# A change to a kernel

A Trainium2 kernel in Tile. Each change is traced through the code before it is run; then its result is given, and at the end why.

## The inputs

From the reference program:

~~~python
D_MODEL = 1024
BATCH = 1
SEQ = 256
DEPTH = 2
GRID_W = 64
HEAD_DIM = 64
ROPE_THETA = 10000.0
NEG_INF = -1e30
LN_EPS = 1e-5
A_HEADS = 8
A_KV_HEADS = 2
A_WINDOW = 128
A_BLOCK = 128
B_HEADS = 8
B_KH = 8
B_KW = 16
B_QW = 16
C_HEADS = 4
C_VDIM = 2 * HEAD_DIM
C_BLOCK = 128
D_WIDTH = 512
D_BLOCKS = 8
D_CONV = 4
LRU_C = 8.0
N_BRANCH = 4
BRANCH_W = 512
PEER_HEADS = 8
PEER_KEYS = 128
PEER_N = PEER_KEYS * PEER_KEYS
PEER_QDIM = 256
PEER_TOPK = 16
PEER_CHUNK = 128
ALPHA = (2.0 * DEPTH) ** 0.25
BETA = (8.0 * DEPTH) ** -0.25
A_Q = A_HEADS * HEAD_DIM
A_KV = A_KV_HEADS * HEAD_DIM
B_QKV = B_HEADS * HEAD_DIM
C_QK = C_HEADS * 2 * HEAD_DIM
C_V = C_HEADS * C_VDIM
GATE_COLS = N_BRANCH * D_MODEL
IN_SPLITS = (A_Q, A_KV, A_KV, B_QKV, B_QKV, B_QKV, C_QK, C_QK, C_V, D_WIDTH, D_WIDTH, GATE_COLS)
IN_COLS = A_Q + 2 * A_KV + 3 * B_QKV + 2 * C_QK + C_V + 2 * D_WIDTH + GATE_COLS
kernel_name = 'hybrid_gated_encoder'
~~~

The reference program's inputs, by name, type and shape:

~~~text
x: float32 [1, 256, 1024]
c: float32 [1, 1024]
w_ada: float32 [2, 1024, 6144]
b_ada: float32 [2, 6144]
w_in: float32 [2, 1024, 8960]
b_gate: float32 [2, 4096]
a_sink: float32 [2, 8]
b_rpb: float32 [2, 8, 15, 31]
c_lambda: float32 [2, 4, 64]
c_norm_g: float32 [2, 512]
d_conv_w: float32 [2, 4, 512]
d_conv_b: float32 [2, 512]
d_wa: float32 [2, 2, 8, 64, 64]
d_ba: float32 [2, 2, 512]
d_wx: float32 [2, 2, 8, 64, 64]
d_bx: float32 [2, 2, 512]
d_lam: float32 [2, 2, 512]
w_branch: float32 [2, 4, 512, 1024]
w_out: float32 [2, 1024, 1024]
ln_g: float32 [2, 2, 1024]
ln_b: float32 [2, 2, 1024]
p_wq: float32 [2, 1024, 2048]
p_subkeys: float32 [2, 8, 2, 128, 128]
p_u: float32 [2, 16384, 1024]
p_v: float32 [2, 16384, 1024]
~~~

## The kernel

This version passes the check below. Parts that the changes do not touch are left out, as marked.

~~~python
import math
from collections import deque
from contextlib import ExitStack
from itertools import cycle
import numpy as np
import concourse.bass as bass
import concourse.tile as tile
from concourse import mybir
F32 = mybir.dt.float32
F32R = mybir.dt.float32r
BF = mybir.dt.bfloat16
F16 = mybir.dt.float16
I32 = mybir.dt.int32
U32 = mybir.dt.uint32
AF = mybir.ActivationFunctionType
OP = mybir.AluOpType
AX = mybir.AxisListType.X
DEPTH, T, D = 2, 256, 1024
NC8 = 8
ALPHA = (2.0 * DEPTH) ** 0.25
EPS = 1e-5
NEG = -1e30
NAREA = 3
NCAND = 4 * 16 + 12 * 4
LATE = 320 + DEPTH * 384
VLAST = 3
GSCALE = 4096.0
P_BADA, P_BG, P_LNG, P_LNB = 0, 96, 160, 192
P_NG, P_CW, P_CB, P_BA, P_BX, P_LAM = 224, 232, 264, 272, 288, 304
NPRM = 320
C_ID, C_PERM, C_IOTA, C_COS, C_SIN, C_MA, C_MB = 0, 128, 256, 384, 640, 896, 1152
NCST = 1216
AQ, AK, AV, BQ, BK, BV, CQ, CK, CV, DX, DG, GATE = 0, 4, 5, 6, 10, 14, 18, 22, 26, 30, 34, 38
ADA = [n for m in range(8) for n in (8 + m, m)] + list(range(16, 48))
class Background:
    def __init__(self, width):
        self.active, self.pending = [None] * width, deque()
    def add(self, make):
        self.pending.append(make)
    def step(self, lane):
        if self.active[lane] is None:
            if not self.pending:
                return None
            self.active[lane] = self.pending.popleft()(lane)
        try:
            return next(self.active[lane])
        except StopIteration:
            self.active[lane] = None
            return 0.0
    def round(self):
        return any([self.step(i) is not None for i in range(len(self.active))])
    def run(self, budget):
        while budget > 0:
            c = self.step(0)
            if c is None:
                return 0.0
            budget -= c
        return -budget
class InOrder:
    def __init__(self, tc, engine):
        self.tc, self.engine = tc, engine
    def __getattr__(self, name):
        f = getattr(self.engine, name)
        return lambda *a, **k: self.tc.keep_in_program_order(f(*a, **k))
class Job:
    def __init__(self, src=None, mm=None, post=None, func=None, pre=None):
        self.src, self.mm, self.post, self.func, self.pre = src, mm, post, func, pre
        self.ready, self.hooks, self.area, self.split = False, [], False, None
def hybrid_encoder(tc, A, stop=None, dump=None):
    nc = tc.nc
    es = ExitStack()
    with es:
        pass
        pp = es.enter_context(tc.tile_pool(name="persist", bufs=1))
        big = es.enter_context(tc.tile_pool(name="big", bufs=1))
        hp = es.enter_context(tc.tile_pool(name="hp", bufs=1))
        st = es.enter_context(tc.tile_pool(name="stream", bufs=2))
        wk = es.enter_context(tc.tile_pool(name="work", bufs=2))
        dr = es.enter_context(tc.tile_pool(name="dram", bufs=1, space=bass.MemoryType.DRAM))
        ps = es.enter_context(tc.tile_pool(name="psum", bufs=1, space=bass.MemoryType.PSUM))
        _body(tc, nc, A, pp, big, hp, st, wk, ps, dr, stop, dump)
def _body(tc, nc, A, pp, big, hp, st, wk, ps, dr, stop, dump):
    V, S, PE = nc.vector, nc.scalar, nc.tensor
    VB, SB = InOrder(tc, V), InOrder(tc, S)
    def bank(k, shape, dt=F32, name="bk"):
        return ps.tile(shape, dt, name=f"{name}{k}", tag=f"k{k}")
    prm = pp.tile([128, NPRM], F32, name="prm")
    nc.sync.dma_start(prm, A["prm"])
    xd = dr.tile([128, NC8, T], F32, name="xd")
    mods = [pp.tile([128, 48], F32, name=f"mods{l}") for l in range(DEPTH)]
    sink = pp.tile([128, 16], F32, name="sink")
    lam = pp.tile([128, DEPTH], F32, name="lamv")
    cst = pp.tile([128, 896], F32, name="cst")
    ident, perm, iota = (cst[:, o:o + 128] for o in (C_ID, C_PERM, C_IOTA))
    cos, sin = cst[:, C_COS:C_COS + T], cst[:, C_SIN:C_SIN + T]
    mska = pp.tile([128, 2, 128], BF, name="mska")
    mskb = pp.tile([128, 64], BF, name="mskb")
    idbf = pp.tile([128, 128], BF, name="idbf")
    iota16 = pp.tile([128, 128], F16, name="iota16")
    ones = pp.tile([128, 1], F32, name="ones")
    sp2 = pp.tile([128, 16], F32, name="sp2")
    spn = pp.tile([128, 16], F32, name="spn")
    hba = pp.tile([128, 32], F32, name="hba")
    hbg = pp.tile([128, 64], F32, name="hbg")
    fold = pp.tile([128, 2, 2, NC8], F32, name="fold")
    opsc = pp.tile([128, NC8], F32, name="opsc")
    state = {"left": [], "leaving": []}
    def make_cact(parts=(0, 1)):
        if 0 in parts:
            one = wk.tile([1, 128], F32, name="onerow", tag="t1k", bufs=5)
            V.memset(one, 1.0)
            state["crow"] = one, []
            for k in range(2):
                c = wk.tile([1, 512], F32, name="crow", tag=f"e{k}", bufs=1)
                th = wk.tile([1, 512], F32, name="silu", tag="pts", bufs=2)
                S.dma_start(c, A["c"][:, k * 512:(k + 1) * 512])
                S.activation(th, c, AF.Tanh, scale=0.5)
                V.scalar_tensor_tensor(c, th, 1.0, c, op0=OP.add, op1=OP.mult)
                state["crow"][1].append(c)
        if 1 in parts:
            one, cs = state["crow"]
            cact = wk.tile([128, D], F32, name="cact", tag="cx", bufs=1)
            for k in range(2):
                p = bank(4 + k, [128, 512], name="cb")
                PE.matmul(p, one, cs[k], start=True, stop=True)
                S.activation(cact[:, k * 512:(k + 1) * 512], p, AF.Copy, scale=0.5)
            state["cact"] = cact
    make_cact()
    def late_setup():
        nc.sync.dma_start(cst, A["cst"][:, :896])
        late = state["raws"][:, NAREA * D:]
        tmp = late[:, :320]
        nc.sync.dma_start(tmp, A["cst"][:, 896:])
        for t, n in ((sink, "a_sink"),):
            nc.sync.dma_start(t, bass.AP(tensor=A[n].tensor, offset=A[n].offset, ap=[[0, 128], [1, 16]]))
        V.tensor_copy(mska, tmp[:, :256].rearrange("p (a b) -> p a b", a=2))
        V.tensor_copy(mskb, tmp[:, 256:])
        V.tensor_copy(idbf, ident)
        V.tensor_copy(iota16, iota)
        V.memset(ones, 1.0)
        V.tensor_scalar(hba, prm[:, P_BA:P_BA + 32], 0.5, None, op0=OP.mult)
        V.tensor_scalar(hbg, prm[:, P_BG:P_BG + 64], 0.5, None, op0=OP.mult)
        lt = late[:, 320:320 + DEPTH * 256].rearrange("p (l a b d) -> p l a b d", l=DEPTH, a=2, b=2)
        nc.sync.dma_start(lt.rearrange("p l a b d -> p (l a b d)"),
                          bass.AP(tensor=A["c_lambda"].tensor, offset=A["c_lambda"].offset, ap=[[0, 128], [1, DEPTH * 256]]))
        d2 = late[:, 320 + DEPTH * 256:].rearrange("p (a d) -> p a d", d=64)
        V.tensor_tensor(d2, lt.rearrange("p l a b d -> p (l a) b d")[:, :, 0], lt.rearrange("p l a b d -> p (l a) b d")[:, :, 1], op=OP.mult)
        s4 = wk.tile([128, DEPTH, 2], F32, name="lams", tag="tiny")
        V.tensor_reduce(s4.rearrange("p l a -> p (l a)"), d2, AX, OP.add)
        e4 = wk.tile([128, DEPTH, 2], F32, name="lame", tag="tiny")
        S.activation(e4, s4, AF.Exp)
        for l in range(DEPTH):
            V.tensor_tensor(lam[:, l:l + 1], e4[:, l, 0:1], e4[:, l, 1:2], op=OP.subtract)
            V.tensor_scalar(lam[:, l:l + 1], lam[:, l:l + 1], 0.8 - 0.6 * math.exp(-0.3 * l), None, op0=OP.add)
        lm = prm[:, P_LAM:P_LAM + 16]
        w = wk.tile([128, 6, 16], F32, name="sp", tag="tiny")
        V.tensor_scalar(w[:, 0], lm, -1.0, None, op0=OP.mult)
        V.tensor_tensor(w[:, 1], w[:, 0], lm, op=OP.min)
        S.activation(w[:, 1], w[:, 1], AF.Exp)
        V.tensor_scalar(w[:, 2], w[:, 1], 2.0, None, op0=OP.add)
        V.reciprocal(w[:, 3], w[:, 2])
        V.tensor_tensor(w[:, 2], w[:, 1], w[:, 3], op=OP.mult)
        V.tensor_tensor(w[:, 3], w[:, 2], w[:, 2], op=OP.mult)
        V.tensor_scalar(w[:, 4], w[:, 3], 2.0 / 19, 2.0 / 17, op0=OP.mult, op1=OP.add)
        for k in (15, 13, 11, 9, 7, 5, 3, 1):
            V.tensor_tensor(w[:, 4], w[:, 4], w[:, 3], op=OP.mult)
            V.tensor_scalar(w[:, 4], w[:, 4], 2.0 / k, None, op0=OP.add)
        V.tensor_tensor(w[:, 4], w[:, 4], w[:, 2], op=OP.mult)
        V.scalar_tensor_tensor(w[:, 5], w[:, 0], 0.0, w[:, 4], op0=OP.max, op1=OP.add)
        V.tensor_scalar(sp2, w[:, 5], 2.0, None, op0=OP.mult)
        V.tensor_scalar(spn, w[:, 5], -4.0, None, op0=OP.mult)
    bgs = dict(attn=Background(2), tail=Background(1), lru=Background(1), small=Background(1), topk=Background(1))
    def drain():
        drain_small()
        drain_small()
        while any([b.round() for b in bgs.values()]):
            pass
    def drained(b):
        while b.round():
            pass
    def drain_small():
        for make in state["left"]:
            bgs["small"].add(make)
        state["left"], state["leaving"] = state["leaving"], []
        drained(bgs["small"])
    def split_hi(hi, src, scale=1.0):
        return S.activation(hi, src, AF.Copy, scale=scale)
    def split_lo(lo, src, hi):
        return V.tensor_tensor(lo, src, hi.bitcast(F32), op=OP.subtract)
    def prod(out, whi, wlo, xhi, xlo, n, start=True, stop=True):
        for c in range(n):
            PE.matmul(out, wlo(c), xhi(c), start=start and c == 0, stop=False)
            PE.matmul(out, whi(c), xlo(c), start=False, stop=False)
            PE.matmul(out, whi(c), xhi(c), start=False, stop=stop and c == n - 1)
    def ada_load(l, i, buf, k=None):
        if k is None:
            nc.sync.dma_start(buf.rearrange("p a b -> p (a b)"), A["w_ada"][l, i])
        else:
            with behind(state["load"]):
                nc.sync.dma_start(buf[:, k], A["w_ada"][l, i, :, k * D:(k + 1) * D])
    def ada_sum(l, i, buf, ks=(0, 1)):
        for k in ks:
            n = ADA[2 * i + k]
            V.tensor_tensor_reduce(out=buf[:, k], in0=buf[:, k], in1=state["cact"], scale=1.0,
                                   scalar=prm[:, P_BADA + 48 * l + n:P_BADA + 48 * l + n + 1],
                                   op0=OP.mult, op1=OP.add, accum_out=mods[l][:, n:n + 1])
    def mains(ks):
        state["banks"] = cycle(ks)
    def main_bank(shape, name):
        return bank(next(state["banks"]), shape, name=name)
    def new_chunks(name):
        return big.tile([128, 8, T], F32, name=name, tag="gB2")
    def new_areas(tag, more=0):
        state["areas"] = big.tile([128, NAREA, 2, NC8, 128], F32R, name="areas", tag="gB0")
        state["raws"] = big.tile([128, NAREA * D + more], F32, name="raws", tag=tag)
    def area_load(i, j):
        nc.sync.dma_start(state["raws"][:, i * D:(i + 1) * D], j.src)
    def area_split(i, j):
        raw = state["raws"][:, i * D:(i + 1) * D].rearrange("p (c m) -> p c m", c=NC8)
        j.split = state["areas"][:, i, 0], state["areas"][:, i, 1]
        split_hi(j.split[0], raw)
        split_lo(j.split[1], raw, j.split[0])
    def behind(*ins):
        es = ExitStack()
        for i in ins:
            es.enter_context(tc.issue_after(i.ins))
        return es
    def new_h():
        hi = hp.tile([128, NC8, T], F32R, name="hhi", tag="hhi")
        lo = hp.tile([128, NC8, T], F32R, name="hlo", tag="hlo")
        return hi, lo
    def stats(r, m, direct):
        if m == 0:
            state["ss"] = wk.tile([128, 2, T], F32, name="lnss", tag="pts", bufs=2)
            state["rs"] = [r]
            S.activation(state["ss"][:, 1], r, AF.Square)
            return
        ss = state["ss"]
        sq = wk.tile([128, T], F32, name="sq", tag="t1k", bufs=5)
        S.activation(sq, r, AF.Square)
        if m < NC8 - direct:
            V.tensor_tensor(ss[:, 0], state["rs"][0], r, op=OP.add)
            state["rs"] = [ss[:, 0]]
        else:
            state["rs"].append(r)
        state["stats_end"] = V.tensor_tensor(ss[:, 1], ss[:, 1], sq, op=OP.add)
    def rsqrt(y, hv):
        w = wk.tile([128, 2, 2], F32, name="newton", tag="newton")
        V.tensor_scalar(w[:, 0].bitcast(I32), hv.bitcast(I32), -0.5, float(0x5f3759df - 2 ** 31 - 2 ** 22), op0=OP.mult, op1=OP.add)
        for k in range(3):
            for t in range(2):
                V.scalar_tensor_tensor(w[:, 1, t:t + 1], w[:, 0, t:t + 1], w[:, 0, t:t + 1], hv[:, t:t + 1], op0=OP.mult, op1=OP.mult)
            V.scalar_tensor_tensor(w[:, 0] if k < 2 else y, w[:, 1], 1.5, w[:, 0], op0=OP.subtract, op1=OP.mult)
    def bcast_col(out, col):
        PE.transpose(out, col.to_broadcast([128, 128]), ident)
    def norm(r, emit):
        with behind(state["stats_end"]):
            split_los(split_his(nsplit + 1 + sum(j.area for j in srcs[nsplit:nsplit + NAREA])))
        stp = bank(7, [128, 2, 2], name="lnst")
        for i, xs in enumerate((state["rs"], [state["ss"][:, 1]])):
            for k, x in enumerate(xs):
                for t in range(2):
                    PE.matmul(stp[:, i, t:t + 1], x[:, t * 128:(t + 1) * 128], ones, start=i == k == t == 0, stop=k == len(xs) - 1,
                              skip_group_check=True)
        w = wk.tile([128, 4, 2], F32, name="lnw", tag="lnw")
        V.tensor_scalar(w[:, 0], stp[:, 0], -1.0 / D, None, op0=OP.mult)
        V.tensor_scalar(w[:, 1], stp[:, 1], 1.0 / D, EPS, op0=OP.mult, op1=OP.add)
        for t in range(2):
            V.scalar_tensor_tensor(w[:, 2, t:t + 1], w[:, 0, t:t + 1], w[:, 0, t:t + 1], w[:, 1, t:t + 1], op0=OP.mult, op1=OP.subtract)
        V.tensor_scalar(w[:, 3], w[:, 2], -0.5, EPS / 2, op0=OP.mult, op1=OP.max)
        rs = wk.tile([128, 2, 2], F32, name="rs", tag="rs")
        rsqrt(rs[:, 0], w[:, 3])
        V.tensor_tensor(rs[:, 1], w[:, 0], rs[:, 0], op=OP.mult)
        b = [bank(6 + i, [128, T], name="lnb") for i in range(2)]
        for i in range(2):
            for t in range(2):
                bcast_col(b[i][:, t * 128:(t + 1) * 128], rs[:, i, t:t + 1])
        for ms in ((0,), (1, 2), (3, 4), (5, 6), (7,)):
            for i, op in enumerate((OP.mult, OP.add)):
                for m in ms:
                    V.tensor_tensor(r[:, m], r[:, m], b[i], op=op)
            for m in ms:
                emit(m)
    def norm_to_h(r, hi, lo, sc, sh, g, b):
        V.tensor_scalar(fold[:, 1, 0], g, ALPHA, None, op0=OP.mult)
        V.tensor_scalar(fold[:, 1, 1], b, ALPHA, None, op0=OP.mult)
        V.tensor_scalar(opsc, sc, 1.0, None, op0=OP.add)
# ... lines 288 to 291 left out
        def emit(m):
            h = wk.tile([128, T], F32, name="hf", tag="t1k", bufs=5)
            S.activation(h, r[:, m], AF.Identity, scale=fold[:, 0, 0, m:m + 1], bias=fold[:, 0, 1, m:m + 1])
            marks["hi"] = split_hi(hi[:, m], h)
            marks["lo"] = split_lo(lo[:, m], h, hi[:, m])
# ... lines 297 to 303 left out
    def areas_of(js, before, n):
        for i, j in enumerate(js[:NAREA]):
            j.area = True
            before[n].hooks.append(lambda i=i, j=j: area_load(i, j))
            before[n + 1 + i].hooks.append(lambda i=i, j=j: area_split(i, j))
    def start_chunk(m):
        ada_sum(0, m, state["ada"][:, m])
        if m == 0:
            state["h"] = new_h()
        hi, lo = state["h"]
        x = state["x"][:, m]
        V.tensor_scalar(opsc[:, m:m + 1], mods[0][:, 8 + m:9 + m], 1.0, None, op0=OP.add)
        h = wk.tile([128, T], F32, name="hf", tag="t1k", bufs=5)
        S.activation(h, x, AF.Identity, scale=opsc[:, m:m + 1], bias=mods[0][:, m:m + 1])
        split_hi(hi[:, m], h)
        split_lo(lo[:, m], h, hi[:, m])
    def start_x():
# ... lines 321 to 324 left out
        state["ada"] = big.tile([128, 8, 2, D], F32, name="ada0", tag="gA")
# ... lines 326 to 332 left out
    def start_end():
        x = state["x"]
        S.activation(x, x, AF.Copy, scale=ALPHA)
        S.dma_start(xd, x)
    def layer(l):
        pv = lambda o, w=1: prm[:, o:o + w]
        def mix_begin():
            m = big.tile([128, 64, T], F32, name="mixA", tag="gA")
            state["m"] = m
            state["bh"] = (big.tile([128, 24, T], F32R, name="mixB0", tag="gB0"), big.tile([128, 8, T], F32R, name="mixB2", tag="gB2"))
            mains((0, 1, 5))
            mf = m.rearrange("p a b -> p (a b)")
            state["wblk"] = mf[:, 55 * 256:63 * 256].rearrange("p (k j) -> p k j", k=16)
            nc.sync.dma_start(state["wblk"], A["d_w"][l])
            state["dxp"] = mf[:, 34 * 256:34 * 256 + 4 * 260].rearrange("p (c t) -> p c t", c=4)
            V.memset(state["dxp"][:, :, 0:2], 0.0)
            V.memset(state["dxp"][:, :, 258:259], 0.0)
        def w_in_job(n, post):
            def mm(hi, lo):
                out = main_bank([128, T], name="main")
                state["out"] = out
                xh, xl = state["h"]
                prod(out, lambda c: hi[:, c], lambda c: lo[:, c], lambda c: xh[:, c], lambda c: xl[:, c], NC8)
                return out
            return Job(src=A["w_in"][l, n], mm=mm, post=post)
        def rope_post(n, slot, scale):
            def post(out):
                raw = wk.tile([128, T], F32, name="ropex", tag="t1k", bufs=5)
                S.activation(raw, out, AF.Copy, scale=scale)
                def gen(lane):
                    yield 0.0
                    rot = bank(2, [128, T], name="rot")
                    PE.matmul(rot, perm, raw, start=True, stop=True)
                    dst = state["m"][:, slot]
                    V.tensor_tensor(dst, raw, cos, op=OP.mult)
                    t2 = wk.tile([128, T], F32, name="ropet", tag="t1k", bufs=5)
                    V.tensor_tensor(t2, rot, sin, op=OP.mult)
                    V.tensor_tensor(dst, dst, t2, op=OP.add)
                state["leaving"].append(gen)
            return post
        def copy_post(slot, scale=1.0):
            def post(out):
                S.activation(state["m"][:, slot], out, AF.Copy, scale=scale)
            return post
        def v_post(dst):
            def post(out):
                raw = wk.tile([128, T], F32, name="vx", tag="t1k", bufs=5)
                S.activation(raw, out, AF.Copy)
                def gen(lane):
                    yield 0.0
                    p = bank(2, [128, 2, 128], name="vt")
                    for t in range(2):
                        PE.transpose(p[:, t], raw[:, t * 128:(t + 1) * 128], ident)
                    V.tensor_copy(dst(), p)
                state["leaving"].append(gen)
            return post
        def vdst(slot, n, k):
            def f():
                v = state["m"][:, slot:slot + n].rearrange("p a b -> p (a b)").rearrange("p (t e) -> p t e", t=2)
                return v[:, :, k * 128:(k + 1) * 128]
            return f
        def vtok(slot, n):
            return state["m"][:, slot:slot + n].rearrange("p a b -> p (a b)").rearrange("p (t e) -> p t e", t=2)
        def bchunk(a, k):
            k = 16 * a + k
            return state["bh"][0][:, k] if k < 24 else state["bh"][1][:, k - 24]
        def bsplit(src, k):
            split_hi(bchunk(0, k), src)
            split_lo(bchunk(1, k), src, bchunk(0, k))
        def to_keys(e, lane):
            pt = bank(3 + lane, [128, 2, T], name="pt")
            for t in range(2):
                for kc in range(2):
                    PE.transpose(pt[:, kc, t * 128:(t + 1) * 128], e[:, t, kc * 128:(kc + 1) * 128], ident)
            S.activation(e, pt, AF.Copy)
            return e
        def e_tile(lane, g):
            if lane == 0:
                return wk.tile([128, 2, T], F32, name="e", tag=f"e{g}", bufs=1)
            return wk.tile([128, 2, T], F32, name="e", tag="pts", bufs=2)
        def scores(s, q, k, pb, mask):
            for t in range(2):
                PE.matmul(s[:, t], q[pb:pb + 64, t * 128:(t + 1) * 128], k[pb:pb + 64], start=True, stop=mask is None)
                if mask is not None:
                    mask(s, t)
        def mask_a(s, t):
            PE.matmul(s[:, t, 128 * (1 - t):128 * (2 - t)], idbf, mska[:, t], start=False, stop=True)
        def mask_b(s, t):
            PE.matmul(s[:, t].rearrange("p (a b) -> p a b", a=4), idbf, mskb[:, None, :].to_broadcast([128, 4, 64]), start=False, stop=True)
        def pair(lane, branch, c):
# ... lines 423 to 425 left out
            for g in range(2):
# ... lines 427 to 437 left out
                w = wk.tile([128, 5, 2], F32, name="aw", tag=f"aw{lane}", bufs=2)
                e = e_tile(lane, g)
                if branch == 0:
                    V.tensor_reduce(w[:, 0], s, AX, OP.max)
                    V.tensor_scalar(w[:, 1], w[:, 0], sink[:, 8 * l + h:8 * l + h + 1], -1.0, op0=OP.max, op1=OP.mult)
                    for t in range(2):
                        S.activation(e[:, t], s[:, t], AF.Exp, bias=w[:, 1, t:t + 1], accum_out=w[:, 2, t:t + 1])
                    S.activation(w[:, 3], w[:, 1], AF.Exp, bias=sink[:, 8 * l + h:8 * l + h + 1])
                else:
                    for t in range(2):
                        V.tensor_tensor_reduce(out=e[:, t], in0=s[:, t], in1=state["bias"][:, t, h], scale=1.0, scalar=-3e38,
                                               op0=OP.add, op1=OP.max, accum_out=w[:, 0, t:t + 1])
                    V.tensor_scalar(w[:, 1], w[:, 0], -1.0, None, op0=OP.mult)
                    for t in range(2):
                        S.activation(e[:, t], e[:, t], AF.Exp, bias=w[:, 1, t:t + 1], accum_out=w[:, 2, t:t + 1])
                yield 1.0
                if branch == 0:
                    V.tensor_tensor(w[:, 2], w[:, 2], w[:, 3], op=OP.add)
                V.reciprocal(w[:, 4], w[:, 2])
                for t in range(2):
                    V.tensor_scalar(e[:, t], e[:, t], w[:, 4, t:t + 1], None, op0=OP.mult)
                yield 0.6
                yield 0.0
                pts.append(to_keys(e, lane))
                yield 0.9
            for kc in range(2):
                for g in range(2):
                    PE.matmul(o[64 * g:64 * g + 64], vsl[g](kc), pts[g][:, kc], start=kc == 0, stop=kc == 1)
            bsplit(o, 4 * branch + c)
        def load_bias():
            b = state["m"][:, 39:55].rearrange("p a b -> p (a b)").rearrange("p (t h k) -> p t h k", h=8, t=2)
            state["bias"] = b
            for t in range(2):
                nc.sync.dma_start(b[:, t].rearrange("p h k -> p (h k)"), A["rpb"][l, t])
        def head_c(lane, c):
            m = state["m"]
            e = []
            w = wk.tile([128, 2, 5, 2], F32, name="cw", tag="cw", bufs=2)
            for g in range(2):
                s = bank(3 + g, [128, 2, T], name="s")
                scores(s, m[:, 13 + c], m[:, 17 + c], 64 * g, None)
                V.tensor_reduce(w[:, g, 0], s, AX, OP.max)
                V.tensor_scalar(w[:, g, 1], w[:, g, 0], -1.0, None, op0=OP.mult)
                e.append(e_tile(c % 2, g))
                for t in range(2):
                    S.activation(e[g][:, t], s[:, t], AF.Exp, bias=w[:, g, 1, t:t + 1], accum_out=w[:, g, 2, t:t + 1])
            yield 1.8
            V.reciprocal(w[:, :, 4], w[:, :, 2])
            V.tensor_scalar(w[:, 1, 4], w[:, 1, 4], lam[:, l:l + 1], -1.0, op0=OP.mult, op1=OP.mult)
            for t in range(2):
                V.tensor_scalar(e[1][:, t], e[1][:, t], w[:, 1, 4, t:t + 1], None, op0=OP.mult)
                V.scalar_tensor_tensor(e[0][:, t], e[0][:, t], w[:, 0, 4, t:t + 1], e[1][:, t], op0=OP.mult, op1=OP.add)
# ... lines 490 to 492 left out
            def tail(lane):
                yield 0.0
                o = bank(6 + c % 2, [128, T], name="oc")
                for kc in range(2):
                    PE.matmul(o, vtok(26, 4)[:, kc, 128 * c:128 * c + 128], pts[:, kc], start=kc == 0, stop=kc == 1)
                od = m[:, 13 + c]
                S.activation(od, o, AF.Copy)
                sq = wk.tile([128, T], F32, name="sqc", tag="t1k", bufs=5)
                S.activation(sq, o, AF.Square)
                yield 0.7
                stc = bank(2, [128, 2], name="stc")
                for t in range(2):
                    PE.matmul(stc[:, t:t + 1], sq[:, t * 128:(t + 1) * 128], ones, start=True, stop=True)
                ms = wk.tile([128, 2, 2], F32, name="msc", tag="cms", bufs=2)
                V.tensor_scalar(ms[:, 0], stc, 0.5 / 128, EPS / 2, op0=OP.mult, op1=OP.add)
# ... lines 508 to 513 left out
                ng = wk.tile([128, 1], F32, name="ngc", tag="cng", bufs=2)
# ... lines 515 to 560 left out
        jobs.append(Job(func=mix_begin))
        first = len(jobs)
        for c in range(4):
            def dxpost(out, c=c):
                S.activation(state["dxp"][:, c, 2:2 + T], out, AF.Copy)
# ... lines 566 to 568 left out
        jobs.append(Job(func=lambda: bgs["lru"].add(lru)))
# ... lines 570 to 573 left out
        def a_ready():
            for c in range(4):
                bgs["attn"].add(lambda lane, c=c: pair(lane, 0, c))
# ... lines 577 to 587 left out
                def b_ready():
                    drained(bgs["lru"])
                    load_bias()
                    for c in range(4):
                        bgs["attn"].add(lambda lane, c=c: pair(lane, 1, c))
# ... lines 593 to 597 left out
        begin_areas.append([j for j in jobs[first:] if j.src is not None])
        def gate_post(k):
            def post(out):
                S.activation(state["gt"][:, k], out, AF.Tanh, scale=0.5, bias=hbg[:, 32 * l + k:32 * l + k + 1])
            return post
        def gates_begin():
            state["gt"] = big.tile([128, 32, T], F32, name="mixG", tag="gB1")
        jobs.append(Job(func=gates_begin))
# ... lines 606 to 608 left out
                def c_ready():
                    drained(bgs["attn"])
                    def heads(lane):
                        for c in range(4):
                            yield from head_c(lane, c)
                            yield 0.0
                    bgs["attn"].add(heads)
                jobs.append(Job(func=c_ready))
        def merge_begin():
            drain()
            state["mx"] = new_h()
            state["r"] = state["m"][:, 5:13]
            nc.sync.dma_start(state["r"], xd)
        jobs.append(Job(func=merge_begin))
        def branch_job(m, half):
            def mm(hi, lo):
                out = main_bank([128, 2, T], name="main")
                for b in range(2):
                    o = 4 * (2 * half + b)
                    prod(out[:, b], lambda c: hi[:, 4 * b + c], lambda c: lo[:, 4 * b + c],
                         lambda c: bchunk(0, o + c), lambda c: bchunk(1, o + c), 4)
                return out
            def post(out):
                gt = state["gt"].rearrange("p (b m) t -> p b m t", m=NC8)[:, 2 * half:2 * half + 2, m]
                tag = "pts" if half else f"e{m % 2}"
                t = wk.tile([128, 2, T], F32, name="gm", tag=tag, bufs=2 if half else 1)
                V.scalar_tensor_tensor(t, gt, 1.0, out, op0=OP.add, op1=OP.mult)
                if half == 0:
                    state["acc"] = t
                else:
                    V.tensor_tensor(t, t, state["acc"], op=OP.add)
                    acc = wk.tile([128, T], F32, name="gacc", tag="t1k", bufs=5)
                    V.tensor_tensor(acc, t[:, 0], t[:, 1], op=OP.add)
                    xh, xl = state["mx"]
                    split_hi(xh[:, m], acc, scale=0.5)
                    V.scalar_tensor_tensor(xl[:, m], acc, 0.5, xh[:, m].bitcast(F32), op0=OP.mult, op1=OP.subtract)
# ... lines 645 to 648 left out
        def stage(i):
            buf = state["m"][:, 55:63].rearrange("p (a b) c -> p a (b c)", a=2)
            ada_load(l, 8 + i // 2, buf, i % 2)
        def staged(i):
            buf = state["m"][:, 55:63].rearrange("p (a b) c -> p a (b c)", a=2)
            ada_sum(l, 8 + i // 2, buf, (i % 2,))
# ... lines 655 to 658 left out
        def out_begin():
            new_areas("gB1")
            sk = new_chunks("subk").rearrange("p a (b c) -> p (a b) c", b=2)
            nc.sync.dma_start(sk, A["subk"][l])
            state["sk"] = sk
        def out_job(m):
            def mm(hi, lo):
                out = main_bank([128, T], name="main")
                xh, xl = state["mx"]
                prod(out, lambda c: hi[:, c], lambda c: lo[:, c], lambda c: xh[:, c], lambda c: xl[:, c], NC8)
                return out
            def post(out):
                r = state["r"][:, m]
                V.scalar_tensor_tensor(r, out, mods[l][:, 16 + m:17 + m], r, op0=OP.mult, op1=OP.add)
                stats(r, m, 1)
            return Job(src=A["w_out"][l, m], mm=mm, post=post)
# ... lines 675 to 680 left out
        def ln1():
            state["h"] = new_h()
            hi, lo = state["h"]
            norm_to_h(state["r"], hi, lo, mods[l][:, 32:40], mods[l][:, 24:32],
                      pv(P_LNG + 16 * l, 8), pv(P_LNB + 16 * l, 8))
        jobs.append(Job(func=ln1))
        def peer_begin():
            mains((0, 1, 5))
            state["GA"] = big.tile([128, 64, T], F32, name="GA", tag="gA")
            tk = big.tile([128, 8192], F32, name="topk", tag="gB1")
            o = 0
            def take(shape, dt=F32):
                nonlocal o
                n = int(np.prod(shape))
                a = tk[:, o:o + n]
                o += n
                if dt != F32:
                    a = a.bitcast(dt)
                if len(shape) == 2:
                    return a.rearrange("p (a b) -> p a b", a=shape[0])
                if len(shape) == 3:
                    return a.rearrange("p (a b c) -> p a b c", a=shape[0], b=shape[1])
                return a
# ... lines 704 to 715 left out
            ijg = wk.tile([128, 4, T, 2], F16, name="ijg", tag="cx", bufs=1)
# ... lines 717 to 721 left out
        jobs.append(Job(func=peer_begin))
        def top16(sets):
            for val, vals, idx, rep in sets:
                VB.max(vals[:, 0:8], val)
            for val, vals, idx, rep in sets:
                VB.match_replace(rep, vals[:, 0:8], val, -3e38)
            for val, vals, idx, rep in sets:
                VB.max(vals[:, 8:16], rep)
            for val, vals, idx, rep in sets:
                VB.max_index(idx[:, 0:8], vals[:, 0:8], val)
            for val, vals, idx, rep in sets:
                VB.max_index(idx[:, 8:16], vals[:, 8:16], rep)
        def scores_gen(k, q):
            def gen(lane):
                tk = state["tk"]
                yield 0.0
                sp = bank(2, [128, 2, 128], name="ssc")
                for t in range(2):
                    PE.matmul(sp[:, t], q[:, t * 128:(t + 1) * 128], state["sk"][:, k], start=True, stop=True)
                s = tk["s"][k]
                S.activation(s, sp, AF.Copy)
                def top(lane):
                    top16([(s[:, t], tk["sv"][t][:, k], tk["si"][:, 16 * t + k], tk["rep"][t]) for t in range(2)])
                    yield 2.05
                bgs["topk"].add(top)
            return gen
        def select_gen():
# ... lines 749 to 777 left out
            sm = wk.tile([128, 2, 16], F32, name="gsum", tag="tiny")
# ... lines 779 to 810 left out
        def slots(lo, hi):
            out = []
            for a, b, key in ((0, 64, "GA"), (64, 88, "GB0"), (88, 96, "GB2"), (96, 128, "GB1")):
                x, y = max(a, lo), min(b, hi)
                if x < y:
                    out.append(state[key][:, x - a:y - a])
            return out
        def weights_gen():
            NB = 4
# ... lines 820 to 822 left out
            def onehots(t0):
                a = wk.tile([128, 2, NB, 128], F16, name="oha", tag=f"e{t0 // NB % 2}", bufs=1)
                b = wk.tile([128, NB, 128], F16, name="ohb", tag="pts", bufs=2)
                V.tensor_tensor(view(a[:, 0]), cols, per_token("iT", t0), op=OP.is_equal)
                V.tensor_tensor(view(b), cols, per_token("jT", t0), op=OP.is_equal)
                V.tensor_tensor(view(a[:, 1]), view(a[:, 0]), per_token("gL", t0), op=OP.mult)
                V.tensor_tensor(view(a[:, 0]), view(a[:, 0]), per_token("gH", t0), op=OP.mult)
                return a, b
            state["GB0"] = big.tile([128, 24, T], F32, name="GB0", tag="gB0")
            state["GB2"] = big.tile([128, 8, T], F32, name="GB2", tag="gB2")
            state["GB1"] = big.tile([128, 32, T], F32, name="GB1", tag="gB1")
# ... lines 834 to 860 left out
        def topk_all(lane):
            yield from select_gen()
            yield from weights_gen()
        def wq_job(k):
            def mm(hi, lo):
                out = main_bank([128, T], name="main")
                xh, xl = state["h"]
                prod(out, lambda c: hi[:, c], lambda c: lo[:, c], lambda c: xh[:, c], lambda c: xl[:, c], NC8)
                return out
            def post(out):
                q = wk.tile([128, T], F32, name="qf", tag="t1k", bufs=5)
                S.activation(q, out, AF.Copy)
                state["leaving"].append(scores_gen(k, q))
                if k == 15:
                    drain_small()
                    drain_small()
                    bgs["topk"].add(topk_all)
# ... lines 878 to 881 left out
        def u_job(j):
            def mm(hi, lo):
                out = main_bank([128, T], name="main")
                xh, xl = state["h"]
                prod(out, lambda c: hi[:, c], lambda c: lo[:, c], lambda c: xh[:, c], lambda c: xl[:, c], NC8)
                return out
            def post(out):
                while j >= 64 and state["GB0"] is None:
                    bgs["topk"].step(0)
                dst = slots(j, j + 1)[0][:, 0]
                n = state["tok"]
                if n:
                    t = wk.tile([128, T], F32, name="gel", tag="t1k", bufs=5)
                    S.activation(t[:, :n], out[:, :n], AF.Gelu_apprx_tanh)
                    if n < T:
                        S.activation(dst[:, n:], out[:, n:], AF.Gelu_apprx_tanh)
                    V.tensor_tensor(dst[:, :n], dst[:, :n], t[:, :n], op=OP.mult)
                else:
                    S.activation(dst, out, AF.Gelu_apprx_tanh)
                state["jc"] = j + 1
# ... lines 902 to 904 left out
        def v_begin():
            drain()
            state["acc4"] = [bank(k, [128, 2, T], name="vacc") for k in range(4)]
        jobs.append(Job(func=v_begin))
        def v_job(j):
            def pre():
                src = slots(j, j + 1)[0][:, 0]
                tag = ("e0", "e1", "pts", "pts")[j % 4]
                w = wk.tile([128, 2, T], F32R, name="wv", tag=tag, bufs=2 if tag == "pts" else 1)
                split_hi(w[:, 0], src)
                split_lo(w[:, 1], src, w[:, 0])
                state["wv", j] = w[:, 0], w[:, 1]
            def three(m, hi, lo, wh, wl, first, last):
                o = state["acc4"][m // 2][:, m % 2]
                PE.matmul(o, hi[:, m], wl, start=first and m % 2 == 0, stop=False, skip_group_check=True)
                PE.matmul(o, lo[:, m], wh, start=False, stop=False, skip_group_check=True)
                PE.matmul(o, hi[:, m], wh, start=False, stop=last, skip_group_check=True)
            def mm(hi, lo):
                held.append((hi, lo) + state.pop(("wv", j)))
                if j < 128 - VLAST:
                    for m in range(NC8):
                        three(m, *held[-1], j == 0, False)
                    held.clear()
                elif j == 127:
                    for m in range(NC8):
                        for i, x in enumerate(held):
                            three(m, *x, False, i == VLAST - 1)
            return Job(src=A["p_v"][l, j], mm=mm, pre=pre)
        held = []
        def load_r():
            r = new_chunks("r2")
            new_areas("gA")
            nc.sync.dma_start(r, xd)
            state["r"] = r
        vjobs = []
        todo = [(l, 20 + i) for i in range(4)] + ([(l + 1, i) for i in range(8)] if l + 1 < DEPTH else [])
        def vstage(i, k):
            if k == 0:
                state["ada", i % 2] = hp.tile([128, 2, D], F32, name="adav", tag=("hhi", "hlo")[i % 2])
            ada_load(*todo[i], state["ada", i % 2], k)
        for j in range(128):
            vjobs.append(v_job(j))
            jobs.append(vjobs[-1])
            if j in (1, 3):
                vjobs[-1].hooks.append(lambda j=j: make_cact((j // 2,)))
            if j == 110:
                jobs.append(Job(func=load_r))
        for i in range(len(todo)):
            for k in range(2):
                vjobs[10 * i + 5 * k].hooks.append(lambda i=i, k=k: vstage(i, k))
                vjobs[10 * i + 5 * k + 4].hooks.append(lambda i=i, k=k: ada_sum(*todo[i], state["ada", i % 2], (k,)))
        if l + 1 < DEPTH:
            state["vjobs"] = vjobs
        def ln2():
            r = state["r"]
            gq = wk.tile([128, NC8], F32, name="gq", tag="gq", bufs=1)
            V.tensor_scalar(gq, mods[l][:, 40:48], 1.0 / GSCALE, None, op0=OP.mult)
            for m in range(NC8):
                V.scalar_tensor_tensor(r[:, m], state["acc4"][m // 2][:, m % 2], gq[:, m:m + 1], r[:, m],
                                       op0=OP.mult, op1=OP.add)
                stats(r[:, m], m, 2)
            g, b = pv(P_LNG + 16 * l + 8, 8), pv(P_LNB + 16 * l + 8, 8)
            if l + 1 < DEPTH:
                state["h"] = new_h()
                hi, lo = state["h"]
                norm_to_h(r, hi, lo, mods[l + 1][:, 8:16], mods[l + 1][:, 0:8], g, b)
            else:
                def emit(m):
                    S.activation(r[:, m], r[:, m], AF.Identity, scale=g[:, m:m + 1], bias=b[:, m:m + 1])
                    nc.sync.dma_start(A["out"][:, m], r[:, m])
                norm(r, emit)
        jobs.append(Job(func=ln2))
    jobs.append(Job(func=start_x))
    for m in range(NC8):
        jobs.append(Job(func=lambda m=m: start_chunk(m)))
    jobs.append(Job(func=start_end))
    jobs.append(Job(func=late_setup))
# ... lines 982 to 984 left out
        j.area = True
# ... lines 986 to 990 left out
    srcs = [j for j in jobs if j.src is not None]
    nload = nsplit = 0
    NRAW, LOOK = 3, 2
    def load(n):
        nonlocal nload
        while nload < min(n, len(srcs)):
            j = srcs[nload]
            if not j.area:
                j.raw = st.tile([128, NC8, 128], F32, name="raw", tag="raw", bufs=NRAW)
                state["load"] = nc.sync.dma_start(j.raw.rearrange("p a b -> p (a b)"), j.src)
            nload += 1
    def split_his(n):
        nonlocal nsplit
        lows = []
        while nsplit < min(n, len(srcs)):
            j = srcs[nsplit]
            if not j.area:
                load(nsplit + 1)
                hi = st.tile([128, NC8, 128], F32R, name="whi", tag="whi", bufs=LOOK + 1)
                lo = st.tile([128, NC8, 128], F32R, name="wlo", tag="wlo", bufs=LOOK + 1)
                split_hi(hi, j.raw)
                lows.append((lo, j.raw, hi))
                j.split = (hi, lo)
            nsplit += 1
        return lows
    def split_los(lows):
        for x in lows:
            split_lo(*x)
        ahead = 0
        n = nsplit
        while ahead < NRAW and n < len(srcs):
            ahead += not srcs[n].area
            n += 1
        load(n)
# ... lines 1025 to 1027 left out
    for i, j in enumerate(jobs):
# ... lines 1029 to 1041 left out
        if nxt.pre is not None:
            nxt.pre()
            nxt.ready = True
        with behind(*state.get("behind", ())):
            lows = split_his(k + 1 + LOOK)
            if lows:
                state["behind"] = ()
        hi, lo = j.split
        for f in j.hooks:
            f()
        for name in ("lru", "attn", "tail"):
            bgs[name].round()
        over = bgs["topk"].run(1.6 - over)
        split_los(lows)
        out = j.mm(hi, lo)
        if j.post is not None:
            last = lambda p=j.post, o=out: p(o)
        k += 1
    if last is not None:
        last()
    if dump is not None:
        dump(state)
def _consts():
    ident = np.eye(128, dtype=np.float32)
    perm = np.zeros((128, 128), np.float32)
    for m in range(128):
        perm[m + 32 if m % 64 < 32 else m - 32, m] = 1.0
    iota = np.broadcast_to(np.arange(128, dtype=np.float32), (128, 128))
    inv = (1.0 / (np.float32(10000.0) ** (np.arange(0, 64, 2, dtype=np.float32) / np.float32(64)))).astype(np.float32)
    ang = np.arange(T, dtype=np.float32)[:, None] * inv[None, :]
    p = np.arange(128)
    cos = np.cos(ang).astype(np.float32)[:, p % 32].T
    sin = np.sin(ang).astype(np.float32)[:, p % 32].T * np.where(p % 64 < 32, -1.0, 1.0).astype(np.float32)[:, None]
    q, k = np.arange(128)[:, None], np.arange(128)[None, :]
    ma = np.concatenate([np.where(k <= q, 0.0, NEG), np.where(k >= q, 0.0, NEG)], axis=1).astype(np.float32)
    qc, kc = q % 64, np.arange(64)[None, :]
    c0 = np.clip(qc - 8, 0, 48)
    mb = np.where((kc >= c0) & (kc < c0 + 16), 0.0, NEG).astype(np.float32)
    return np.ascontiguousarray(np.concatenate([ident, perm, iota, cos, sin, ma, mb], axis=1).astype(np.float32))
def _cols(a, n):
    return a.reshape(-1, n, 128).transpose(2, 0, 1).reshape(128, -1)
def _blocks(w):
    L, K, N = w.shape
    return np.ascontiguousarray(w.reshape(L, K // 128, 128, N // 128, 128).transpose(0, 3, 2, 1, 4)).reshape(L, N // 128, 128, K)
def layout(i):
    i = {k: np.asarray(v) for k, v in i.items()}
    heads = [c + 4 * g for c in range(4) for g in range(2)]
    o = {}
    o["x"] = np.ascontiguousarray(i["x"][0].T.reshape(8, 128, T).transpose(1, 0, 2))
    o["c"] = np.ascontiguousarray(i["c"])
    o["prm"] = np.ascontiguousarray(np.concatenate([
        _cols(i["b_ada"], 48), _cols(i["b_gate"], 32), _cols(i["ln_g"], 8), _cols(i["ln_b"], 8),
        _cols(i["c_norm_g"], 4), _cols(i["d_conv_w"], 4), _cols(i["d_conv_b"], 4),
        _cols(i["d_ba"], 4), _cols(i["d_bx"], 4), _cols(i["d_lam"], 4)], axis=1))
    o["cst"] = _consts()
    o["a_sink"] = np.ascontiguousarray(i["a_sink"])
    o["c_lambda"] = np.ascontiguousarray(i["c_lambda"])
    a = i["w_ada"].transpose(0, 2, 1).reshape(DEPTH, 48, 128, D)[:, ADA].reshape(DEPTH, 24, 2, 128, D)
    o["w_ada"] = np.ascontiguousarray(a.transpose(0, 1, 3, 2, 4)).reshape(DEPTH, 24, 128, 2 * D)
    w = i["w_in"]
    wa = w[:, :, :512].reshape(DEPTH, D, 8, 64)[:, :, heads].reshape(DEPTH, D, 512)
# ... lines 1103 to 1124 left out
def kernel(**inputs):
    import concourse.bacc as bacc
    from concourse.bass_utils import run_bass_kernel_spmd
    arrays = layout(inputs)
    nc = bacc.Bacc("TRN2", target_bir_lowering=False, num_devices=1)
    aps = {n: nc.dram_tensor(f"in_{n}", a.shape, mybir.dt.from_np(a.dtype), kind="ExternalInput").ap() for n, a in arrays.items()}
    aps["out"] = nc.dram_tensor("out_x", (128, NC8, T), F32, kind="ExternalOutput").ap()
    with tile.TileContext(nc) as tc:
        hybrid_encoder(tc, aps)
    r = run_bass_kernel_spmd(nc, [{f"in_{n}": a for n, a in arrays.items()}], core_ids=[0])
    y = r.results[0]["out_x"]
    return np.ascontiguousarray(y.transpose(1, 0, 2).reshape(D, T).T).reshape(1, T, D)
~~~

## The check

Each version is built for the chip and then run in the instruction-level simulator with its race detector on. The run must end, and the outputs must be finite and agree with the reference within bounds. A version can fail by a data race, a semaphore race, a deadlock, NaN or inf, wrong values, a read of memory that it has not written, or a refusal by the build. The simulator fills memory that was never written with NaN and refuses most reads of bytes that still belong to an earlier tile. Tile gives a tile its slot at its first write; tiles of one tag take their slots in the order in which the code first writes them, while other ready work may be reordered; a deadlock over slots is found when the kernel is built. The race detector takes semaphore waits and drains, with what follows from them, as order. Queue order serves between TensorE's matmuls and transposes, except in the row-tile case below; on another engine it does not order a compute instruction's write after an earlier compute instruction's read, whatever the distance. It also counts as data races, when nothing orders them, two engines on one PSUM bank and 32-partition quadrant, reads included; two matmuls from different row tiles of one tiling mode into one bank and quadrant; and two Pool instructions in which different Q7 cores both read or both write the same 16 partitions, the cores being counted from each operand's start partition. A wait on an engine's compute instruction covers its earlier compute instructions. Most reads of SBUF or PSUM bytes last written under another tensor's name are refused, padding included.

## Change 1, to the kernel above

~~~diff
--- before.py
+++ after.py
@@ -28,7 +28,7 @@
 P_BADA, P_BG, P_LNG, P_LNB = 0, 96, 160, 192
 P_NG, P_CW, P_CB, P_BA, P_BX, P_LAM = 224, 232, 264, 272, 288, 304
 NPRM = 320
-C_ID, C_PERM, C_IOTA, C_COS, C_SIN, C_MA, C_MB = 0, 128, 256, 384, 640, 896, 1152
+C_ID, C_IOTA, C_COS, C_SIN, C_MASK = 0, 128, 256, 512, 768
 NCST = 1216
 AQ, AK, AV, BQ, BK, BV, CQ, CK, CV, DX, DG, GATE = 0, 4, 5, 6, 10, 14, 18, 22, 26, 30, 34, 38
 ADA = [n for m in range(8) for n in (8 + m, m)] + list(range(16, 48))
@@ -90,8 +90,8 @@
     mods = [pp.tile([128, 48], F32, name=f"mods{l}") for l in range(DEPTH)]
     sink = pp.tile([128, 16], F32, name="sink")
     lam = pp.tile([128, DEPTH], F32, name="lamv")
-    cst = pp.tile([128, 896], F32, name="cst")
-    ident, perm, iota = (cst[:, o:o + 128] for o in (C_ID, C_PERM, C_IOTA))
+    cst = pp.tile([128, C_MASK], F32, name="cst")
+    ident, iota = (cst[:, o:o + 128] for o in (C_ID, C_IOTA))
     cos, sin = cst[:, C_COS:C_COS + T], cst[:, C_SIN:C_SIN + T]
     mska = pp.tile([128, 2, 128], BF, name="mska")
     mskb = pp.tile([128, 64], BF, name="mskb")
@@ -127,10 +127,10 @@
             state["cact"] = cact
     make_cact()
     def late_setup():
-        nc.sync.dma_start(cst, A["cst"][:, :896])
+        nc.sync.dma_start(cst, A["cst"][:, :C_MASK])
         late = state["raws"][:, NAREA * D:]
         tmp = late[:, :320]
-        nc.sync.dma_start(tmp, A["cst"][:, 896:])
+        nc.sync.dma_start(tmp, A["cst"][:, C_MASK:])
         for t, n in ((sink, "a_sink"),):
             nc.sync.dma_start(t, bass.AP(tensor=A[n].tensor, offset=A[n].offset, ap=[[0, 128], [1, 16]]))
         V.tensor_copy(mska, tmp[:, :256].rearrange("p (a b) -> p a b", a=2))
@@ -357,17 +357,16 @@
             return Job(src=A["w_in"][l, n], mm=mm, post=post)
         def rope_post(n, slot, scale):
             def post(out):
-                raw = wk.tile([128, T], F32, name="ropex", tag="t1k", bufs=5)
-                S.activation(raw, out, AF.Copy, scale=scale)
+                dst = state["m"][:, slot]
+                rot = wk.tile([128, T], F32, name="ropet", tag="t1k", bufs=5)
+                S.activation(dst, out, AF.Copy, scale=scale)
+                for a, b in ((0, 32), (32, 0), (64, 96), (96, 64)):
+                    nc.sync.dma_start(rot[a:a + 32], dst[b:b + 32])
                 def gen(lane):
                     yield 0.0
-                    rot = bank(2, [128, T], name="rot")
-                    PE.matmul(rot, perm, raw, start=True, stop=True)
-                    dst = state["m"][:, slot]
-                    V.tensor_tensor(dst, raw, cos, op=OP.mult)
-                    t2 = wk.tile([128, T], F32, name="ropet", tag="t1k", bufs=5)
-                    V.tensor_tensor(t2, rot, sin, op=OP.mult)
-                    V.tensor_tensor(dst, dst, t2, op=OP.add)
+                    V.tensor_tensor(dst, dst, cos, op=OP.mult)
+                    V.tensor_tensor(rot, rot, sin, op=OP.mult)
+                    V.tensor_tensor(dst, dst, rot, op=OP.add)
                 state["leaving"].append(gen)
             return post
         def copy_post(slot, scale=1.0):
@@ -945,8 +944,8 @@
         for j in range(128):
             vjobs.append(v_job(j))
             jobs.append(vjobs[-1])
-            if j in (1, 3):
-                vjobs[-1].hooks.append(lambda j=j: make_cact((j // 2,)))
+            if j in (0, 5):
+                vjobs[-1].hooks.append(lambda j=j: make_cact((0 if j == 0 else 1,)))
             if j == 110:
                 jobs.append(Job(func=load_r))
         for i in range(len(todo)):
@@ -1063,9 +1062,6 @@
         dump(state)
 def _consts():
     ident = np.eye(128, dtype=np.float32)
-    perm = np.zeros((128, 128), np.float32)
-    for m in range(128):
-        perm[m + 32 if m % 64 < 32 else m - 32, m] = 1.0
     iota = np.broadcast_to(np.arange(128, dtype=np.float32), (128, 128))
     inv = (1.0 / (np.float32(10000.0) ** (np.arange(0, 64, 2, dtype=np.float32) / np.float32(64)))).astype(np.float32)
     ang = np.arange(T, dtype=np.float32)[:, None] * inv[None, :]
@@ -1077,7 +1073,7 @@
     qc, kc = q % 64, np.arange(64)[None, :]
     c0 = np.clip(qc - 8, 0, 48)
     mb = np.where((kc >= c0) & (kc < c0 + 16), 0.0, NEG).astype(np.float32)
-    return np.ascontiguousarray(np.concatenate([ident, perm, iota, cos, sin, ma, mb], axis=1).astype(np.float32))
+    return np.ascontiguousarray(np.concatenate([ident, iota, cos, sin, ma, mb], axis=1).astype(np.float32))
 def _cols(a, n):
     return a.reshape(-1, n, 128).transpose(2, 0, 1).reshape(128, -1)
 def _blocks(w):
~~~

### Trace

1. The hunks, in order.
 - Constants: `C_PERM`, `C_MA` and `C_MB` go. The offsets become 0, 128, 256, 512, 768. `NCST` stays 1216.
 - `cst` becomes [128, 768] and `perm` is dropped.
 - `late_setup` splits its two `cst` DMAs at column 768.
 - `rope_post`: ACT now writes `state["m"][:, slot]` at post time, and four SP DMAs fill a `t1k` tile with swapped 32-partition blocks. The bank 2 matmul and the `raw` tile go. Three V operations remain in `gen`.
 - V-phase hooks: `make_cact` part 0 moves from j=1 to j=0, and part 1 from j=3 to j=5. Tags `t1k`, `e0`, `e1`, `pts`, `cx` and banks 4 and 5 are touched.
 - `_consts`: `perm` is no longer built or concatenated.

2. Do the constant columns still line up? The concatenation is now ident 128, iota 128, cos 256, sin 256, ma 256, mb 64, so 1088 in all. The starts are 0, 128, 256, 512, 768, 1024. `A["cst"][:, 768:]` has 320 columns, which matches `tmp = late[:, :320]`. `mska` takes the first 256 and `mskb` the last 64. The DRAM shape comes from `a.shape`, and no printed line uses `NCST`. This closes.

3. Does the partition swap equal the old matmul? Old: column m picks row m+32 if m % 64 < 32, else row m-32. New: `rot[0:32]` takes `dst[32:64]`, `rot[32:64]` takes `dst[0:32]`, `rot[64:96]` takes `dst[96:128]`, and `rot[96:128]` takes `dst[64:96]`. For m=0 both give row 32; for m=40 both give row 8; for m=127 both give row 95. The sign stays in `sin`. All four blocks are written, so V reads no unwritten byte of `rot`.

4. Are the new DMAs legal and ordered? Both sides are F32 in SBUF, partitions come from dim 0, and there is no cast, so an SP issue is allowed. The DMAs read `dst` after the ACT write. `V.tensor_tensor(dst, dst, cos, ...)` overwrites `dst` after those reads. These are tracked tile accesses, so the semaphore waits are generated. The full completion count is what the Trainium skill's page "DMA: Bandwidth & Descriptors" requires before data counts as landed, and the wait on each DMA carries it.

5. Does the earlier write of `dst` hit a live slot? It used to happen in `gen`, and now happens in `post`. The job lines that give the slots, and the slices in `pair`, are left out, so nothing is guessed. The printed C slots are 13+c and 17+c, away from the bias at 39:55, `wblk` at 55:63 and `dxp` from 34.

6. Does the `t1k` ring tighten? Previously `raw` was held from post to `gen`, and `t2` was taken in `gen`. Now one `rot` is held over the same stretch. Pressure does not grow.

7. What do the moved hooks do to `e0` and `e1`, each with bufs=1? At j=0 part 0 writes `crow` into `e0` and `e1`. `wv(4)` then wants `e0` and `wv(5)` wants `e1`. Those slots come free only when the broadcast matmuls of part 1, now at j=5, have read `cs[k]`. `mm(4)` needs `wv(4)` and is traced before those matmuls. Is that a cycle? The broadcast matmul needs only `one`, `cs[k]` and banks 4 and 5, while the v products use banks 0 to 3. Ready work may be moved ahead, and nothing in the matmul needs `wv(4)`. This alone forces reordering on PE but not a dependency loop.

8. Who writes `cact` before each read in the v phase? The readers are the hooks `vjobs[10 * i + 5 * k + 4]`, which call `ada_sum(*todo[i], ..., (k,))`.
 - i=0, k=0: j=4.
 - i=0, k=1: j=9.
 - Middle, i=5, k=0: j=54.
 - Last in layer 0, i=11, k=1: j=119.
 The writer, part 1, ran at j=3 before the change, ahead of j=4. It now runs at j=5. So at j=4 the lookup `in1=state["cact"]` finds the previous Python object.

9. Which tile is that in layer 0? It is the `cact` from the opening `make_cact()`, tag `cx`, bufs=1. Between it and j=4, `peer_begin` creates `ijg` with `tag="cx", bufs=1`. `ijg` belongs to the top-k stage, whose output the u jobs multiply into `dst`. Part of its filling and reading is left out, but it serves that stage and `drain()` in `v_begin` ends the stage before j=0. In the passing code the opening tile's last reader is a `staged` sum before the peer part, so its slot is free for `ijg`. Now its accessors include a sum in the v phase.

10. Can the slot order still be met? The release of a tile depends on all its accessors. Follow the chain:
 - `ijg` needs the only `cx` slot, so it needs the release of the opening `cact`.
 - That release needs the `ada_sum` of j=4.
 - That sum reads `adav`, tag `hhi`, filled by `vstage(0, 0)` at j=0. `adav` takes the slot of `state["h"]` hi.
 - That slot frees only after every `wq_job` and `u_job` product has read it.
 - The u products cycle through banks 0, 1 and 5, so they need earlier posts. With `n` tokens ready a post does `V.tensor_tensor(dst[:, :n], dst[:, :n], t[:, :n], ...)`, on weights made by the top-k stage, and its `t` holds a `t1k` slot. With 128 posts they cannot all run before those weights.
 - The weights come through `ijg`.
 The chain closes on itself. Unlike step 7, no reordering helps, because every link is data or a slot.

11. Could it end as a stale read instead? That needs the opening tile to give up its slot before its last traced reader. The release rule, depending on all accessors, holds the slot instead, so the first symptom is the missing slot. If a release could come early, the read at j=4 would meet bytes owned by `ijg`. Layer 1 repeats the pattern for its own j=4 with the tile built in layer 0.

12. Weighing: the constants and the rope swap hold. The `e0`/`e1` squeeze is only tight. The reader at j=4 sits ahead of its writer at j=5 on every schedule, and it stretches the old `cact` across `ijg` in a single-slot tag. The forecast is a slot deadlock found at build, with a refused stale read as the less likely form.

Verdict before the run: it deadlocks (chance of passing: 4 in 100).

### Result

The version deadlocked.

~~~text
DeadlockException: Deadlock detected!
Tile ngc_18185 (needed by I-18186, InstTensorScalarPtr from kernel.py::514) is waiting for a slot of tag 'cng' of pool 'work' (bufs=2); all of that tag's slots are held by ngc_17735, ngc_17977.
Tile raws_14683 (needed by I-15027, InstDMACopy from kernel.py::217) is waiting for a slot of tag 'gA' of pool 'big' (bufs=1); all of that tag's slots are held by GA_4409.
Tile ijg_4411 (needed by I-6244, InstActivation from kernel.py::64) is waiting for a slot of tag 'cx' of pool 'work' (bufs=1); all of that tag's slots are held by cact_106.
Tile ijg2_6573 (needed by I-6574, InstMatmult from kernel.py::802) is waiting for a slot of tag 'k2' of pool 'psum' (bufs=1); all of that tag's slots are held by ijg2_6240.
Tile gel_6624 (needed by I-6625, InstActivation from kernel.py::894) is waiting for a slot of tag 't1k' of pool 'work' (bufs=5); all of that tag's slots are held by gel_6366, gel_6416, gel_6471, gel_6526, gel_6566.
Tile main5_6744 (needed by I-6745, InstMatmult from kernel.py::192) is waiting for a slot of tag 'k5' of pool 'psum' (bufs=1); all of that tag's slots are held by main5_6599.
Tile main0_6799 (needed by I-6800, InstMatmult from kernel.py::192) is waiting for a slot of tag 'k0' of pool 'psum' (bufs=1); all of that tag's slots are held by main0_6639.
Tile whi_6773 (needed by I-6775, InstActivation from kernel.py::187) is waiting for a slot of tag 'whi' (without tag= or offset=, a tile's tag is its name) of pool 'stream' (bufs=3); all of that tag's slots are held by whi_6628, whi_6668, whi_6723.
Tile main1_6854 (needed by I-6855, InstMatmult from kernel.py::192) is waiting for a slot of tag 'k1' of pool 'psum' (bufs=1); all of that tag's slots are held by main1_6694.
Tile raw_6797 (needed by I-6798, InstDMACopy from kernel.py::999) is waiting for a slot of tag 'raw' (without tag= or offset=, a tile's tag is its name) of pool 'stream' (bufs=3); all of that tag's slots are held by raw_6637, raw_6692, raw_6742.
[cut]
~~~

## Trying a fix

Steps 8 to 10 found it: in the message ijg_4411 waits for tag 'cx' (bufs=1), held by cact_106, the opening tile. The hook numbers `(0, 5)` set it off. Part 1 has to be traced before the sum at j=4, in both layers.

~~~diff
--- before.py
+++ after.py
@@ -945,5 +945,5 @@
             vjobs.append(v_job(j))
             jobs.append(vjobs[-1])
-            if j in (0, 5):
+            if j in (0, 3):
                 vjobs[-1].hooks.append(lambda j=j: make_cact((0 if j == 0 else 1,)))
             if j == 110:
~~~

Part 1 at j=3 rebinds `state["cact"]` before the first v-phase sum, so cact_106 can release 'cx' to `ijg`. Part 0 stays at j=0: its rows take `e0` and `e1` after `wv(0)` and `wv(1)`, and the broadcasts need only banks 4 and 5, so no loop over those tags is seen. The rope swap keeps its new form; its earlier write to slots whose job lines are left out is the remaining risk. Chance of passing: 88 in 100.

The patched version passed the check.

The pass confirms that part 1 at j=3 ends the deadlock; it does not test `e0` and `e1` with part 1 at j=5, and the patched version was not run on a chip. The patch cures the fault and gives up the later place of part 1. Part 0 at j=0, the rope swap and the new constants passed together, none tested alone. The order of `wv(0)` and `wv(1)` before the rows rests partly on left-out loop lines.

## Why change 1 failed

A slot stays taken until the last access that the code traces has finished, and `state["cact"]` is looked up when a hook is traced, not when its instruction runs. The slot part of the rule follows from the tile release of step 10; `bufs=1` on `cx` leaves `ijg` no other slot. Before the change, part 1 at j=3 rebound the reference one job ahead of the first v-phase sum, so the opening tile had no reader in the v phase, and its slot could pass to `ijg`.

On a chip. The build stops while the instructions are being ordered, so no program exists and nothing reaches a chip.

The trace in hindsight. The forecast was right. Steps 8 to 10 decided it, and the message confirms the pair of `ijg` and `cact` by name. Step 9 rested on left-out lines for where the `staged` sums sit and how `ijg` is filled, and step 10 for how the weights pass through `ijg`. Step 5 left the slots of `pair` open. The patched version keeps the constants and the rope swap as changed, so its pass bears out steps 2 to 4 in their results and shows no fault from the earlier write of step 5 or the ring of step 6. Step 7's squeeze on `e0` and `e1` with part 1 at j=5 was not run alone.

To carry over. When a hook that rebuilds a shared tile moves within a job loop, list the job numbers of every reader of the Python reference. A reader left ahead of the rebuild keeps the old tile alive across any other tile of the same single-slot tag. It is a deadlock when that reader in turn waits for work that needs the other tile, as the sum at j=4 does through `adav`.
